# A change to a kernel

A Trainium2 kernel in Tile. Each change is traced through the code before it is run; then its result is given, and at the end why.

## The reference

~~~python
import numpy as np
def setup_inputs():
    B, N = 8, 2176
    return {
        "a": np.random.randn(B, N, N).astype(np.float32),
        "b": np.random.randn(B, N, N).astype(np.float32),
    }
def reference(a, b):
    prod = np.matmul(a, b)
    traces = np.diagonal(prod, axis1=1, axis2=2).sum(axis=-1)
    return traces.astype(np.float32)
import numpy as _np_drawn
_drawn = setup_inputs
def setup_inputs():
    _np_drawn.random.seed(228853995)
    return _drawn()
~~~

## The kernel

This version passes the check below.

~~~python
from contextlib import ExitStack
import concourse.bass as bass
import concourse.tile as tile
from concourse import mybir
from concourse._compat import with_exitstack
class Counted:
    def __init__(self, nc, name):
        self.sem, self.count = nc.alloc_semaphore(name), 0
    def by(self, ins, n=1):
        ins.then_inc(self.sem, n)
        self.count += n
        return self.count
@with_exitstack
def kernel_body(
    ctx: ExitStack,
    tc: tile.TileContext,
    a: bass.AP,
    b: bass.AP,
    out: bass.AP,
):
    nc = tc.nc
    P = 128
    BATCH, N, N2 = a.shape
    assert N == N2 and N % P == 0
    NT = N // P
    SIX, FIVE = 6, 5
    TWICE = 2 * SIX
    assert TWICE + FIVE == NT
    LAST = BATCH - 1
    bf16 = mybir.dt.bfloat16
    f32 = mybir.dt.float32
    MUL, ADD = mybir.AluOpType.mult, mybir.AluOpType.add
    SLOTS = 3
    HALF = 8 * P
    const = ctx.enter_context(tc.tile_pool(name="const", bufs=1))
    big = ctx.enter_context(tc.tile_pool(name="big", bufs=1))
    psum = ctx.enter_context(tc.tile_pool(name="psum", bufs=1, space=bass.MemoryType.PSUM))
    at = big.tile([P, NT, N], bf16, tag="at")
    a_six = big.tile([P, TWICE, N], bf16, tag="a_six")
    b_six = big.tile([P, TWICE, N], bf16, tag="b_six")
    five = big.tile([P, FIVE, N], bf16, tag="five")
    identity32 = const.tile([P, P], f32, tag="identity32")
    identity16 = const.tile([P, P], bf16, tag="identity16")
    ones = const.tile([P, 1], f32, tag="ones")
    sums = const.tile([P, 2 * LAST], f32, tag="sums")
    late = const.tile([P, 8], f32, tag="late")
    diagonal = const.tile([P, P], bf16, tag="diagonal")
    result = const.tile([P, BATCH], f32, tag="result")
    slots = [psum.tile([P, 8, P], f32, tag=f"aT{k}", name=f"aT{k}") for k in range(SLOTS)]
    trace_ps = psum.tile([P, P], f32, tag="trace")
    total = psum.tile([1, 2 * LAST + 8], f32, tag="total")
    groups = [(0, SIX), (SIX * P, SIX), (TWICE * P, FIVE)]
    def tiles_of(rows, start, m):
        words = rows.bitcast(f32)
        dst = at[:, :, start:start + P * m].rearrange("q v (p r) -> q v p r", r=m)
        pairs, singles = [], []
        for first, bm in groups:
            v = first // P
            if bm % 2 == 0:
                for t in range(bm // 2):
                    pairs.append((v + 2 * t, first // 2 + t, bm // 2))
            else:
                singles += [(v + r, first + r, bm) for r in range(bm)]
        for v, c0, step in pairs:
            yield (
                [(f32, r, words[:, r, c0:c0 + step * (P - 1) + 1:step]) for r in range(m)],
                dst[:, v:v + 2, :, :],
                lambda ps: ps[:, 0:m, :].bitcast(bf16).rearrange("q r (p s) -> q s p r", s=2),
            )
        each = 16 // m
        for at0 in range(0, len(singles), each):
            some = singles[at0:at0 + each]
            yield (
                [
                    (bf16, n * m + r, rows[:, r, c0:c0 + step * (P - 1) + 1:step])
                    for n, (_, c0, step) in enumerate(some) for r in range(m)
                ],
                dst[:, some[0][0]:some[0][0] + len(some), :, :],
                lambda ps, k=len(some): ps.bitcast(bf16).rearrange("q a b -> q (a b)")[
                    :, 0:k * m * P
                ].rearrange("q (n r p) -> q n p r", r=m, p=P),
            )
    six_tiles = [
        t for g in range(2)
        for t in tiles_of(a_six[:, g * SIX:(g + 1) * SIX, :], g * SIX * P, SIX)
    ]
    five_tiles = list(tiles_of(five, TWICE * P, FIVE))
    tiles = five_tiles + six_tiles
    EACH, HEAD = len(tiles), len(five_tiles)
    SECOND = HEAD + len(six_tiles) // 2
    on_vector = [n for n in range(EACH) if n % 4 == 3]
    on_scalar = [n for n in range(EACH) if n % 4 != 3]
    def flat(t):
        return t.rearrange("p r k -> p (r k)")
    def six(src):
        return src[0:TWICE * P, :].rearrange("(g p r) k -> p g (r k)", g=2, r=SIX)
    def rows_of(src, start, m, r0, r1):
        return src[start:start + P * m, :].rearrange("(p r) k -> p (r k)", r=m)[:, r0 * N:r1 * N]
    by_twos = "p (g r) k -> p g (r k)"
    def last_b(v):
        if v < TWICE:
            return b_six[:, v, :]
        return five[:, v - TWICE, :]
    class Piece:
        def __init__(self, v0, v1, lo=0, hi=N, parts=((0, P),)):
            self.v0, self.v1, self.lo, self.hi, self.parts = v0, v1, lo, hi, parts
            t, base = (b_six, 0) if v0 < TWICE else (five, TWICE)
            start, m = next((s, m) for s, m in groups if s <= v0 * P < s + m * P)
            r0, r1 = v0 - start // P, v1 - start // P
            assert r1 <= m and (v1 - v0 == 1 or (lo, hi) == (0, N))
            self.dst = flat(t[:, v0 - base:v1 - base, :])[:, lo:hi + (v1 - v0 - 1) * N]
            src = b[LAST, start:start + P * m, :].rearrange("(p r) k -> p (r k)", r=m)
            self.src = src[:, r0 * N + lo:(r1 - 1) * N + hi]
    pieces = [
        Piece(0, 3), Piece(3, 6), Piece(6, 9), Piece(9, 12), Piece(12, 14),
        Piece(14, 15, parts=((0, 8), (8, 120), (120, P))), Piece(15, 16),
        Piece(16, 17, 4 * P, N), Piece(16, 17, P, 4 * P), Piece(16, 17, 0, P),
    ]
    shares = [
        (0, N, 0), (0, N, 0), (0, N, 0), (0, N, 0), (0, 0, 6), (0, N, 0), (HALF, N, 2),
        (4 * P, 8 * P, 0), (0, 0, 0), (0, 0, 0),
    ]
    words, middle = flat(b_six[:, 0:2, :].bitcast(f32)), N // 2
    nc.scalar.dma_start(out=words, in_=rows_of(a[0], TWICE * P, FIVE, 0, 1))
    nc.scalar.copy(out=five[:, 0, :middle], in_=words[:, :middle])
    nc.vector.tensor_copy(out=five[:, 0, middle:], in_=words[:, middle:])
    with tc.tile_critical(no_gpsimd_drain=True) as section:
        def counted(name):
            return Counted(nc, name)
        d_a6, d_a5, d_b6, d_b5 = (counted(f"load_{x}") for x in ("a6", "a5", "b6", "b5"))
        d_half = [counted(f"half{g}") for g in range(2)]
        d_late = [counted(f"late{n}") for n in range(len(pieces))]
        zeros, ready = counted("zeros"), counted("ready")
        moved, made = nc.alloc_semaphore("moved"), nc.alloc_semaphore("made")
        free = [nc.alloc_semaphore(f"free{k}") for k in range(SLOTS)]
        scalar_done, vector_done = counted("scalar_done"), counted("vector_done")
        product, early, added = counted("product"), counted("early"), counted("added")
        parts, summed, resulted = counted("parts"), counted("summed"), counted("resulted")
        stored, idle = counted("stored"), nc.alloc_semaphore("idle")
        gp = nc.gpsimd
        arrivals = []
        def fetch(count, dst, src, opens=0):
            reached = count.by(gp.dma_start(out=dst, in_=src), 16)
            if opens:
                arrivals.append((count.sem, reached, opens))
        for n in range(BATCH):
            if n == 0:
                fetch(d_a5, flat(five[:, 1:FIVE, :]), rows_of(a[0], TWICE * P, FIVE, 1, FIVE), 1)
            else:
                gp.wait_ge(product.sem, 2 * n - 1)
                fetch(d_a5, flat(five), rows_of(a[n], TWICE * P, FIVE, 0, FIVE), 1)
                gp.wait_ge(made, EACH * n)
            if n < LAST:
                fetch(d_a6, a_six.rearrange(by_twos, g=2), six(a[n]), 2)
            else:
                for g in range(2):
                    fetch(
                        d_half[g], flat(a_six[:, g * SIX:(g + 1) * SIX, :]),
                        rows_of(a[n], g * SIX * P, SIX, 0, SIX), 1,
                    )
            if n == 0:
                tc.wait_critical_data_deps()
                gp.wait_ge(zeros.sem, 2)
                for t in (identity32, identity16):
                    ready.by(gp.affine_select(
                        out=t, in_=t, compare_op=mybir.AluOpType.not_equal, fill=1.0, base=0,
                        pattern=[[-1, P]], channel_multiplier=1,
                    ))
            if n < LAST:
                gp.wait_ge(made, EACH * n + HEAD)
                fetch(d_b5, flat(five), rows_of(b[n], TWICE * P, FIVE, 0, FIVE))
                if n:
                    gp.wait_ge(product.sem, 2 * n)
                fetch(d_b6, b_six.rearrange(by_twos, g=2), six(b[n]))
                continue
            gp.wait_ge(product.sem, 2 * n)
            for k, piece in enumerate(pieces):
                if piece.v0 == TWICE:
                    gp.wait_ge(made, EACH * n + HEAD)
                for p0, p1 in piece.parts:
                    fetch(d_late[k], piece.dst[p0:p1], piece.src[p0:p1])
        for _ in range(20):
            gp.sem_inc(idle)
        gp.drain()
        sp = nc.sync
        for sem, reached, opens in arrivals:
            sp.wait_ge(sem, reached)
            sp.sem_inc(moved, opens)
        pe = nc.tensor
        pe.wait_ge(ready.sem, 3)
        for k in range(SLOTS):
            pe.sem_inc(free[k])
        with pe.Fori(0, BATCH):
            for n, (moves, _, _) in enumerate(tiles):
                if n in (0, HEAD, SECOND):
                    pe.wait_ge(moved, 1).then_inc(moved, -1)
                ps = slots[n % SLOTS]
                pe.wait_ge(free[n % SLOTS], 1).then_inc(free[n % SLOTS], -1)
                for dtype, place, src in moves:
                    if dtype == f32:
                        last = pe.transpose(ps[:, place, :], src, identity32)
                    else:
                        ps16 = ps.bitcast(bf16).rearrange("q a b -> q (a b)")
                        last = pe.transpose(ps16[:, place * P:(place + 1) * P], src, identity16)
                last.then_inc(made, 1)
        pe.wait_ge(product.sem, 2 * LAST)
        early.by(pe.matmul(total[:, 0:2 * LAST], ones, sums, start=True, stop=True))
        pe.wait_ge(scalar_done.sem, BATCH)
        pe.wait_ge(vector_done.sem, BATCH)
        work = []
        for k, (piece, (lo, hi, more)) in enumerate(zip(pieces, shares)):
            mine = []
            for v in range(piece.v0, piece.v1):
                row = last_b(v)
                for c in range(piece.lo, piece.hi, P):
                    if not lo <= c < hi:
                        mine.append((k, at[:, v, c:c + P], row[:, c:c + P]))
            work += mine
            if more:
                x = at[:, piece.v1 - 1, :]
                work += [(k, x[:, 0:P], x[:, 0:4 * P])] * more
        waited, real = -1, [w for w in work if w[2].shape[-1] == P]
        for w in work:
            k, x, y = w
            if k != waited:
                pe.wait_ge(d_late[k].sem, d_late[k].count)
                waited = k
            if y.shape[-1] == P:
                ins = pe.matmul(trace_ps, x, y, start=w is real[0], stop=w is real[-1])
            else:
                pe.matmul(slots[0][:, 0:4, :], x, y, start=True, stop=True)
        added.by(ins)
        act = nc.scalar
        for n in range(BATCH):
            for t in on_scalar:
                _, dst, view = tiles[t]
                if t == on_scalar[0] and n:
                    act.wait_ge(product.sem, 2 * n)
                act.wait_ge(made, EACH * n + t + 1)
                ins = act.copy(out=dst, in_=view(slots[t % SLOTS]))
                if t != on_scalar[-1]:
                    ins.then_inc(free[t % SLOTS], 1)
                else:
                    scalar_done.by(ins)
        dve = nc.vector
        ready.by(dve.memset(ones, 1.0))
        for t in (identity32, identity16):
            zeros.by(dve.memset(t, 0.0))
        def multiply_reduce(x, y, acc, out=None):
            return dve.tensor_tensor_reduce(
                out=x if out is None else out, in0=x, in1=y, scale=1.0, scalar=0.0,
                op0=MUL, op1=ADD, accum_out=acc,
            )
        for n in range(BATCH):
            for t in on_vector:
                _, dst, view = tiles[t]
                if t == on_vector[0] and n:
                    dve.wait_ge(product.sem, 2 * n)
                dve.wait_ge(made, EACH * n + t + 1)
                ins = dve.tensor_copy(out=dst, in_=view(slots[t % SLOTS]))
                if t != on_vector[-1]:
                    ins.then_inc(free[t % SLOTS], 1)
                else:
                    vector_done.by(ins)
            dve.wait_ge(vector_done.sem, n + 1).then_inc(free[on_vector[-1] % SLOTS], 1)
            dve.wait_ge(scalar_done.sem, n + 1).then_inc(free[on_scalar[-1] % SLOTS], 1)
            if n == LAST:
                continue
            for k, (load, t, v0) in enumerate(((d_b5, five, TWICE), (d_b6, b_six, 0))):
                dve.wait_ge(load.sem, 16 * (n + 1))
                product.by(multiply_reduce(
                    flat(at[:, v0:v0 + t.shape[1], :]), flat(t), sums[:, 2 * n + k:2 * n + k + 1],
                ))
        dve.wait_ge(early.sem, 1)
        dve.reduce_sum(
            out=result[:1, 0:LAST],
            in_=total[:, 0:2 * LAST].rearrange("o (b n) -> o b n", n=2),
            axis=mybir.AxisListType.X,
        )
        cols = 0
        for k, (piece, (lo, hi, _)) in enumerate(zip(pieces, shares)):
            if hi > lo:
                dve.wait_ge(d_late[k].sem, d_late[k].count)
                t, base = (b_six, 0) if piece.v0 < TWICE else (five, TWICE)
                if piece.v1 - piece.v0 > 1:
                    x = flat(at[:, piece.v0:piece.v1, :])
                    y = flat(t[:, piece.v0 - base:piece.v1 - base, :])
                else:
                    x, y = at[:, piece.v0, lo:hi], last_b(piece.v0)[:, lo:hi]
                parts.by(multiply_reduce(x, y, late[:, cols:cols + 1]))
                cols += 1
        dve.wait_ge(added.sem, 1)
        parts.by(multiply_reduce(identity32, trace_ps, late[:, cols:cols + 1], out=diagonal))
        cols += 1
        pe.wait_ge(parts.sem, cols)
        summed.by(pe.matmul(
            total[:, 2 * LAST:2 * LAST + cols], ones, late[:, :cols], start=True, stop=True,
        ))
        dve.wait_ge(summed.sem, 1)
        resulted.by(dve.reduce_sum(
            out=result[:1, LAST:], in_=total[:, 2 * LAST:2 * LAST + cols],
            axis=mybir.AxisListType.X,
        ))
        sp.wait_ge(resulted.sem, 1)
        stored.by(sp.dma_start(
            out=out.rearrange("(a b) -> a b", a=1), in_=result[:1, :],
        ), 16)
    landed = gp.to_reg(16)
    awaited = gp.wait_ge(stored.sem, landed).then_inc(stored.sem, 1)
    tc.add_manual_dep(
        awaited.ins, section.name,
        mybir.DependencyInfo(mybir.DependencyClass.NoSync, mybir.DependencyReason.DATA),
    )
_INS = ['a', 'b']
_OUTS = [((8,), 'float32')]
def kernel(**inputs):
    import numpy as _np
    import concourse.bacc as _bacc
    import concourse.tile as _tile
    from concourse import mybir as _mybir
    from concourse.bass_utils import run_bass_kernel_spmd as _run
    nc = _bacc.Bacc("TRN2", target_bir_lowering=False, num_devices=1)
    arrays, args = {}, []
    for name in _INS:
        a = _np.ascontiguousarray(inputs[name])
        if a.dtype.kind in "iu":
            a = a.astype(_np.int64)
        arrays[f"in_{name}_dram"] = a
        args.append(nc.dram_tensor(f"in_{name}_dram", a.shape, _mybir.dt.from_np(a.dtype), kind="ExternalInput").ap())
    for i, (shape, dtype) in enumerate(_OUTS):
        dt = _mybir.dt.from_np(_np.dtype(dtype))
        args.append(nc.dram_tensor(f"out_{i}_dram", shape, dt, kind="ExternalOutput").ap())
    with _tile.TileContext(nc) as tc:
        kernel_body(tc, *args)
    r = _run(nc, [arrays], core_ids=[0])
    got = tuple(r.results[0][f"out_{i}_dram"] for i in range(len(_OUTS)))
    return got[0]
~~~

## The check

Each version is built for the chip and then run in the instruction-level simulator with its race detector on. The run must end, and the outputs must be finite and agree with the reference within bounds. A version can fail by a data race, a semaphore race, a deadlock, NaN or inf, wrong values, a read of memory that it has not written, or a refusal by the build. The simulator fills memory that was never written with NaN and refuses most reads of bytes that still belong to an earlier tile. Tile gives a tile its slot at its first write; tiles of one tag take their slots in the order in which the code first writes them, while other ready work may be reordered; a deadlock over slots is found when the kernel is built.

## Change 1, to the kernel above

~~~diff
--- before.py
+++ after.py
@@ -43,12 +43,13 @@
     identity16 = const.tile([P, P], bf16, tag="identity16")
     ones = const.tile([P, 1], f32, tag="ones")
     sums = const.tile([P, 2 * LAST], f32, tag="sums")
-    late = const.tile([P, 8], f32, tag="late")
+    late = const.tile([P, 10], f32, tag="late")
     diagonal = const.tile([P, P], bf16, tag="diagonal")
     result = const.tile([P, BATCH], f32, tag="result")
     slots = [psum.tile([P, 8, P], f32, tag=f"aT{k}", name=f"aT{k}") for k in range(SLOTS)]
     trace_ps = psum.tile([P, P], f32, tag="trace")
-    total = psum.tile([1, 2 * LAST + 8], f32, tag="total")
+    total = psum.tile([1, 10], f32, tag="total")
+    early_ps = slots[1][:1, 0, 0:2 * LAST]
     groups = [(0, SIX), (SIX * P, SIX), (TWICE * P, FIVE)]
     def tiles_of(rows, start, m):
         words = rows.bitcast(f32)
@@ -112,14 +113,13 @@
             src = b[LAST, start:start + P * m, :].rearrange("(p r) k -> p (r k)", r=m)
             self.src = src[:, r0 * N + lo:(r1 - 1) * N + hi]
     pieces = [
-        Piece(0, 3), Piece(3, 6), Piece(6, 9), Piece(9, 12), Piece(12, 14),
-        Piece(14, 15, parts=((0, 8), (8, 120), (120, P))), Piece(15, 16),
+        Piece(0, 3), Piece(3, 6), Piece(6, 8), Piece(8, 10), Piece(10, 12), Piece(12, 14),
+        Piece(14, 15), Piece(15, 16),
         Piece(16, 17, 4 * P, N), Piece(16, 17, P, 4 * P), Piece(16, 17, 0, P),
     ]
-    shares = [
-        (0, N, 0), (0, N, 0), (0, N, 0), (0, N, 0), (0, 0, 6), (0, N, 0), (HALF, N, 2),
-        (4 * P, 8 * P, 0), (0, 0, 0), (0, 0, 0),
-    ]
+    all_rows = [(p.v0, p.v1, 0, N) for p in pieces]
+    shares = all_rows[:5] + [(12, 13, 0, N), all_rows[6], (15, 16, HALF, N), (16, 17, 4 * P, 8 * P), None, None]
+    WARM = 5
     words, middle = flat(b_six[:, 0:2, :].bitcast(f32)), N // 2
     nc.scalar.dma_start(out=words, in_=rows_of(a[0], TWICE * P, FIVE, 0, 1))
     nc.scalar.copy(out=five[:, 0, :middle], in_=words[:, :middle])
@@ -187,10 +187,7 @@
             sp.wait_ge(sem, reached)
             sp.sem_inc(moved, opens)
         pe = nc.tensor
-        pe.wait_ge(ready.sem, 3)
-        for k in range(SLOTS):
-            pe.sem_inc(free[k])
-        with pe.Fori(0, BATCH):
+        def transposes():
             for n, (moves, _, _) in enumerate(tiles):
                 if n in (0, HEAD, SECOND):
                     pe.wait_ge(moved, 1).then_inc(moved, -1)
@@ -203,33 +200,34 @@
                         ps16 = ps.bitcast(bf16).rearrange("q a b -> q (a b)")
                         last = pe.transpose(ps16[:, place * P:(place + 1) * P], src, identity16)
                 last.then_inc(made, 1)
-        pe.wait_ge(product.sem, 2 * LAST)
-        early.by(pe.matmul(total[:, 0:2 * LAST], ones, sums, start=True, stop=True))
+        with pe.Fori(0, 2) as turn:
+            with pe.If(turn):
+                pe.wait_ge(ready.sem, 3)
+                for k in range(SLOTS):
+                    pe.sem_inc(free[k])
+                with pe.Fori(0, BATCH):
+                    transposes()
         pe.wait_ge(scalar_done.sem, BATCH)
         pe.wait_ge(vector_done.sem, BATCH)
         work = []
-        for k, (piece, (lo, hi, more)) in enumerate(zip(pieces, shares)):
-            mine = []
+        for k, (piece, share) in enumerate(zip(pieces, shares)):
+            v0, v1, lo, hi = share or (0, 0, 0, 0)
             for v in range(piece.v0, piece.v1):
-                row = last_b(v)
                 for c in range(piece.lo, piece.hi, P):
-                    if not lo <= c < hi:
-                        mine.append((k, at[:, v, c:c + P], row[:, c:c + P]))
-            work += mine
-            if more:
-                x = at[:, piece.v1 - 1, :]
-                work += [(k, x[:, 0:P], x[:, 0:4 * P])] * more
-        waited, real = -1, [w for w in work if w[2].shape[-1] == P]
-        for w in work:
-            k, x, y = w
+                    if not (v0 <= v < v1 and lo <= c < hi):
+                        work.append((k, at[:, v, c:c + P], last_b(v)[:, c:c + P]))
+        waited = -1
+        for n, (k, x, y) in enumerate(work):
             if k != waited:
+                if waited == WARM:
+                    held = at[:, pieces[WARM].v1 - 1, 0:8 * P].bitcast(f32)
+                    pe.matmul(slots[0][:, 0:4, :], identity32, held, start=True, stop=True)
                 pe.wait_ge(d_late[k].sem, d_late[k].count)
                 waited = k
-            if y.shape[-1] == P:
-                ins = pe.matmul(trace_ps, x, y, start=w is real[0], stop=w is real[-1])
-            else:
-                pe.matmul(slots[0][:, 0:4, :], x, y, start=True, stop=True)
+            ins = pe.matmul(trace_ps, x, y, start=n == 0, stop=n == len(work) - 1)
         added.by(ins)
+        pe.wait_ge(product.sem, 2 * LAST)
+        early.by(pe.matmul(early_ps, ones, sums, start=True, stop=True))
         act = nc.scalar
         for n in range(BATCH):
             for t in on_scalar:
@@ -271,35 +269,33 @@
                 product.by(multiply_reduce(
                     flat(at[:, v0:v0 + t.shape[1], :]), flat(t), sums[:, 2 * n + k:2 * n + k + 1],
                 ))
-        dve.wait_ge(early.sem, 1)
-        dve.reduce_sum(
-            out=result[:1, 0:LAST],
-            in_=total[:, 0:2 * LAST].rearrange("o (b n) -> o b n", n=2),
-            axis=mybir.AxisListType.X,
-        )
         cols = 0
-        for k, (piece, (lo, hi, _)) in enumerate(zip(pieces, shares)):
-            if hi > lo:
+        for k, share in enumerate(shares):
+            if share:
+                v0, v1, lo, hi = share
                 dve.wait_ge(d_late[k].sem, d_late[k].count)
-                t, base = (b_six, 0) if piece.v0 < TWICE else (five, TWICE)
-                if piece.v1 - piece.v0 > 1:
-                    x = flat(at[:, piece.v0:piece.v1, :])
-                    y = flat(t[:, piece.v0 - base:piece.v1 - base, :])
+                t, base = (b_six, 0) if v0 < TWICE else (five, TWICE)
+                if v1 - v0 > 1:
+                    x = flat(at[:, v0:v1, :])
+                    y = flat(t[:, v0 - base:v1 - base, :])
                 else:
-                    x, y = at[:, piece.v0, lo:hi], last_b(piece.v0)[:, lo:hi]
+                    x, y = at[:, v0, lo:hi], last_b(v0)[:, lo:hi]
                 parts.by(multiply_reduce(x, y, late[:, cols:cols + 1]))
                 cols += 1
         dve.wait_ge(added.sem, 1)
         parts.by(multiply_reduce(identity32, trace_ps, late[:, cols:cols + 1], out=diagonal))
         cols += 1
+        dve.wait_ge(early.sem, 1)
+        dve.reduce_sum(
+            out=result[:1, 0:LAST],
+            in_=early_ps.rearrange("o (b n) -> o b n", n=2),
+            axis=mybir.AxisListType.X,
+        )
         pe.wait_ge(parts.sem, cols)
-        summed.by(pe.matmul(
-            total[:, 2 * LAST:2 * LAST + cols], ones, late[:, :cols], start=True, stop=True,
-        ))
+        summed.by(pe.matmul(total[:, :cols], ones, late[:, :cols], start=True, stop=True))
         dve.wait_ge(summed.sem, 1)
         resulted.by(dve.reduce_sum(
-            out=result[:1, LAST:], in_=total[:, 2 * LAST:2 * LAST + cols],
-            axis=mybir.AxisListType.X,
+            out=result[:1, LAST:], in_=total[:, :cols], axis=mybir.AxisListType.X,
         ))
         sp.wait_ge(resulted.sem, 1)
         stored.by(sp.dma_start(
~~~

### Trace

1. Hunks in order.
- `late` grows to 10 columns. `total` becomes `[1, 10]`. `early_ps` aliases `slots[1]`, partition 0, place 0, columns 0:14.
- `pieces` grows to 11, with 11 `d_late` semaphores. `shares` become `(v0, v1, lo, hi)` or None. `WARM = 5`.
- The transposes move into `transposes()`, called under `Fori(0, 2)`, `If(turn)`, `Fori(0, BATCH)`. The `ready` wait and the `free` increments move inside. The early matmul moves to the end.
- `work` is rebuilt. The bf16 filler matmuls are replaced by one fp32 matmul into `slots[0][:, 0:4, :]` that reads `at` row 13.
- The VectorE late loop uses the new shares. The early `reduce_sum` moves behind the diagonal product. The last matmul writes `total[:, :cols]`.

2. Constants. N = 2176, NT = 17, TWICE = 12, LAST = 7.
- Each `tiles_of` call yields 3 + 3 pairs. It also yields 5 singles in chunks of `16 // m`: 3 chunks for m = 6 and 2 for m = 5.
- HEAD = 8, `six_tiles` = 18, EACH = 26, SECOND = 17.
- `on_vector[-1]` = 23 (slot 2) and `on_scalar[-1]` = 25 (slot 1).
- PSUM holds three slots of 4 KiB (6 banks), plus `trace` and `total`: 8 banks, as before.

3. Do the pieces meet `assert r1 <= m`?
- `Piece(6, 8)`: start 768, r = 0..2. `Piece(8, 10)`: r = 2..4. `Piece(10, 12)`: r = 4..6, m = 6.
- `Piece(12, 14)`: start 1536, r = 0..2, m = 5. The pieces with v0 = 14, 15, 16 reach r1 = 3, 4, 5.
- Rows 0..16 are each loaded once, and row 16 comes in columns 512:N, 128:512 and 0:128.
- Every piece has a single part, so each `d_late[k].count` is 16.
- `gp.wait_ge(made, EACH * n + HEAD)` still fires at `piece.v0 == TWICE` (k = 5), before `five` is refilled.

4. Is every product counted once? `shares` has 5 + 6 = 11 entries.
- k = 0..4: VectorE takes rows 0..11 whole, and TensorE takes nothing.
- k = 5: VectorE takes row 12 and TensorE takes row 13, 17 blocks.
- k = 6: VectorE takes row 14.
- k = 7: VectorE takes row 15, columns 1024:N. TensorE takes 0:1024, 8 blocks.
- k = 8: VectorE takes row 16, columns 512:1024. TensorE takes 1024:2176, 9 blocks.
- k = 9 gives TensorE 3 blocks and k = 10 gives it 1.
- Nine shares plus the diagonal give `cols` = 10, which fills `late` and `total` exactly. `pe.wait_ge(parts.sem, cols)` waits for 10 increments.

5. The loop nest. Turn 0 skips the body and turn 1 runs it, so `free[k]` is raised once and 8 × 26 = 208 increments reach `made`.
- On trip 0, tiles 0, 1 and 2 take the three initial `free` counts, and tile 3 waits for the copy of tile 0.
- On a middle trip, tile 0 needs the release by tile 24 of the previous batch, and tile 1 needs the release behind `scalar_done`.
- `moved` receives 1 + 2 per batch (1 + 1 + 1 on the last) and loses 3 per batch.
- `ready` reaches 3 from the `ones` memset and two `affine_select`s, none of which waits on TensorE.
- The builder's `Fori` and `If` code is not printed, so the acceptance of `pe.If(turn)` with a nested loop cannot be settled from the code.

6. Does the warm matmul race with VectorE? It is issued when k moves from 5 to 7, because k = 6 has no TensorE work and `waited == WARM` holds once.
- It reads `held = at[:, 13, 0:1024].bitcast(f32)`, which is 512 fp32 columns.
- `multiply_reduce` writes `out=x` into `at`. The share `(12, 13, 0, N)` keeps that write on row 12, and the next share writes row 14. Row 13 is read only by TensorE in the last batch.
- In the last batch the writers of row 13 are the copies, closed by `pe.wait_ge(scalar_done.sem, BATCH)` and `pe.wait_ge(vector_done.sem, BATCH)`. Those waits also end the last reads of `slots[0]` (tile 24 precedes tile 25 on ScalarE).

7. Is that matmul legal and finite?
- Both operands are fp32 in SBUF. The output is 4 × 128 × 4 = 2048 bytes. The Trainium skill, page "PSUM — Partial Sum Buffer", limits one matmul output to a 2 KiB bank, and the first half of a bank-aligned slot is exactly one bank.
- Each word joins two finite bf16 values. The upper one supplies the exponent, so the fp32 is finite and the identity product is finite too. Nothing reads it.
- It sits inside the open `trace_ps` group. The same page states that a first-matmul flag clears the bits of its own bank only, and `trace_ps` lies in another bank, so the partial sum keeps accumulating.

8. `early_ps` in `slots[1]`.
- Its last reader is the ScalarE copy of tile 25, which increments `scalar_done`. Tile 19 on VectorE precedes tile 23 and `vector_done`. TensorE has waited on both at BATCH.
- `sums` is complete at `pe.wait_ge(product.sem, 2 * LAST)`, and `ones` is covered by the `ready` wait.
- `start=True` overwrites 14 columns. The reader stands behind `dve.wait_ge(early.sem, 1)` and reads those 14.
- The early matmul may overlap the VectorE read of `trace_ps` after `added`. The banks differ, so no collision arises.

9. What went with the moved `pe.wait_ge(product.sem, 2 * LAST)`? It used to precede the `work` matmuls.
- They read `at`, last overwritten by the batch 6 products. Batch 7 copies wait on `product.sem` at 14 on both engines before signalling done, so the order still holds through those semaphores.
- They read `five` after `d_late[k]`.

10. VectorE neighbours.
- The late loop no longer follows the `early` wait. Its first product reads `at` rows 0..2 after `dve.wait_ge(vector_done.sem, n + 1)` and the `scalar_done` wait at n = 7, and reads `b_six` after `d_late[0]`.
- The diagonal product writes `diagonal` and `late[:, 9]`. The early reduce that follows touches neither.
- Is `result[:1, 0:LAST]` finished before the store? The store waits on `resulted`, raised by the final `reduce_sum`, and the early reduce carries no increment of its own. It is now directly ahead of `dve.wait_ge(summed.sem, 1)` and the final reduce. The PSUM page calls the VectorE queue strict FIFO, so the later instruction follows it through the same datapath. The two write disjoint columns and neither reads `result`, so no same-engine read of fresh data occurs.

11. Is there a cycle? TensorE waits in turn on `d_late`, `product` 14 and `parts` 10. VectorE raises `parts` to 10 after `added`, which needs only loads, and then waits on `early`, which TensorE issues before its `parts` wait. `summed` follows from there, so every wait is met. `total` is written only by the last matmul and read after `summed`.

12. Weighing. No race, miscount or unwritten read follows from the printed lines. The riskiest new access is the early matmul into `slots[1]`, closed by `pe.wait_ge(scalar_done.sem, BATCH)` on the write side and `dve.wait_ge(early.sem, 1)` on the read side. The open points are the build of the nested `If`, and the reduce that has no increment of its own. The forecast is a pass.

Verdict before the run: it passes the check (chance of passing: 77 in 100).

### Result

The version passed the check. It also gave the right result on a Trainium2 chip.

## Why change 1 passed

A near version failed with a data race:

~~~text
PsumBankConflict: PSUM bank conflict (core 0): PE WRITE(total_79) and the earlier DVE READ(total_79) both use PSUM bank 7, partitions 0-31, and nothing orders them: the earlier instruction is DVE instruction #101 and engine PE is only synchronized with DVE instructions through #100.
Prior Instruction I-1003 : DVE TensorReduce wait:S[early]>=1 out=[dt.float32@result_74_set:[[8, 1], [1, 7]]] in=[dt.float32@total_79_set:[[24, 1], [2, 7], [1, 2]]] op=AluOpType.add axis=AxisListType.X 
[cut]
~~~

From that version to this one:

~~~diff
--- before.py
+++ after.py
@@ -49,5 +49,6 @@
     slots = [psum.tile([P, 8, P], f32, tag=f"aT{k}", name=f"aT{k}") for k in range(SLOTS)]
     trace_ps = psum.tile([P, P], f32, tag="trace")
-    total = psum.tile([1, 2 * LAST + 10], f32, tag="total")
+    total = psum.tile([1, 10], f32, tag="total")
+    early_ps = slots[1][:1, 0, 0:2 * LAST]
     groups = [(0, SIX), (SIX * P, SIX), (TWICE * P, FIVE)]
     def tiles_of(rows, start, m):
@@ -227,5 +228,5 @@
         added.by(ins)
         pe.wait_ge(product.sem, 2 * LAST)
-        early.by(pe.matmul(total[:, 0:2 * LAST], ones, sums, start=True, stop=True))
+        early.by(pe.matmul(early_ps, ones, sums, start=True, stop=True))
         act = nc.scalar
         for n in range(BATCH):
@@ -288,15 +289,12 @@
         dve.reduce_sum(
             out=result[:1, 0:LAST],
-            in_=total[:, 0:2 * LAST].rearrange("o (b n) -> o b n", n=2),
+            in_=early_ps.rearrange("o (b n) -> o b n", n=2),
             axis=mybir.AxisListType.X,
         )
         pe.wait_ge(parts.sem, cols)
-        summed.by(pe.matmul(
-            total[:, 2 * LAST:2 * LAST + cols], ones, late[:, :cols], start=True, stop=True,
-        ))
+        summed.by(pe.matmul(total[:, :cols], ones, late[:, :cols], start=True, stop=True))
         dve.wait_ge(summed.sem, 1)
         resulted.by(dve.reduce_sum(
-            out=result[:1, LAST:], in_=total[:, 2 * LAST:2 * LAST + cols],
-            axis=mybir.AxisListType.X,
+            out=result[:1, LAST:], in_=total[:, :cols], axis=mybir.AxisListType.X,
         ))
         sp.wait_ge(resulted.sem, 1)
~~~

The weak place is the moved early `reduce_sum`. It now follows the last `parts.by(...)` and raises no semaphore. TensorE's final matmul waits only on `pe.wait_ge(parts.sem, cols)`, with `cols` = 10, so it can run while VectorE is still reading the early sums.

The line `early_ps = slots[1][:1, 0, 0:2 * LAST]` makes that overlap harmless. The reduce reads a bank of `slots[1]`, and the matmul writes `total` in another bank. The alias is safe because TensorE has waited for `scalar_done` and `vector_done` at `BATCH`, and it writes `slots[1]` no more after the early matmul.

In the near version both results shared `total`, 14 + 10 = 24 columns. The message names the reduce `I-1003` (`wait:S[early]>=1`, DVE #101) reading bank 7, partitions 0-31, while TensorE is synchronized only through #100, likely the diagonal product. The write is not printed; it is likely the final matmul into columns 14:24.

The rule comes from the Trainium skill, page "PSUM — Partial Sum Buffer": two engines on one bank and quadrant at the same time collide even at disjoint columns. The message agrees with it. The near version on a chip: not run.

The original kernel also shared `total`, but its early reduce stood before the late products, so the `parts` wait covered it.

The trace in hindsight. Steps 8 and 11 carried the result: the early sums sit in `slots[1]`, and "`total` is written only by the last matmul". No step noticed that the moved reduce can overlap that matmul, so step 12 ranked the wrong access as riskiest.

Step 9 is false in "last overwritten by the batch 6 products". The batch 7 copies are the last to write the blocks of `at` that the `work` matmuls read; the waits it cites still order the reads.

Step 11 is false in "which needs only loads". `added` also stands behind TensorE's waits on `scalar_done` and `vector_done` at `BATCH`; both engines meet these before VectorE's late products, so there is still no cycle.

Step 5 rested on unprinted `Fori` and `If` code, and the build accepted the nest. Step 10 drew completion order from FIFO queue order, which was a guess. The detector accepted it, the original kernel has the same reduce without an increment, and the chip run gave the right result without proving that order.

To carry over. When a VectorE read of PSUM moves behind the last increment that TensorE waits on, list the matmuls that can now run beside it and compare their bank and quadrant with the read's. Disjoint columns of one bank do not separate them.
